# A change to a kernel

A Trainium2 kernel in raw Bass. Each change is traced through the code before it is run; then its result is given, and at the end why.

## The inputs

From the reference program:

~~~python
D_MODEL = 1024
BATCH = 1
SEQ = 1024
DEPTH = 1
SSM_WIDTH = D_MODEL // 2
SSM_GROUP = 16
SSM_GROUPS = SSM_WIDTH // SSM_GROUP
SSM_STATE = 64
N_HEADS = 8
HEAD_DIM = 64
ATTN_WIDTH = N_HEADS * HEAD_DIM
KV_DIM = HEAD_DIM
IDX_HEADS = 4
IDX_DIM = 64
INDEX_TOPK = 256
Q_BLOCK = 128
N_BRANCH = 2
D_FF = -(-8 * D_MODEL // (3 * 256)) * 256
RMS_EPS = 1e-6
DT_MIN = 1e-3
DT_MAX = 1e-1
IN_SIZES = (SSM_WIDTH, ATTN_WIDTH, KV_DIM, KV_DIM, IDX_HEADS * IDX_DIM, IDX_DIM, IDX_HEADS, N_BRANCH * D_MODEL)
IN_COLS = sum(IN_SIZES)
IN_SPLITS = tuple(int(s) for s in np.cumsum(IN_SIZES)[:-1])
DEPTH_2 = 2
SSD_HEAD_DIM = 64
SSD_WIDTH = D_MODEL
SSD_HEADS = SSD_WIDTH // SSD_HEAD_DIM
SSD_GROUPS = 4
SSD_STATE = 128
SSD_CONV = 4
SSD_CHUNK = 128
SSD_CONV_CH = SSD_WIDTH + 2 * SSD_GROUPS * SSD_STATE
DA_QK_DIM = 64
DA_V_DIM = 128
DA_HEADS = D_MODEL // DA_V_DIM
DA_QK_WIDTH = DA_HEADS * 2 * DA_QK_DIM
DA_WIDTH = DA_HEADS * DA_V_DIM
REL_BUCKETS = 32
REL_MAX_DIST = 128
def setup_inputs(seed=0):
    out = dict(first_inputs(seed))
    for name, value in second_inputs(seed + 1).items():
        if name != "x":
            out[name + "_2"] = value
    return out
def setup_inputs(seed=0):
    import zlib
    import numpy as np
    out = dict(_drawn_inputs(seed))
    spreads = {}
    factors = {'norm1_g': 3.127,
     'A_re': 8.0,
     'B_re': 3.105,
     'B_im': 3.172,
     'C_re': 3.15,
     'C_im': 3.205,
     'b_glu': 8.0,
     'q_norm_g': 8.0,
     'k_norm_g': 8.0,
     'idx_k_norm_g': 6.019}
    for name, (base, spread) in spreads.items():
        noise = np.random.default_rng([zlib.crc32(name.encode()), seed]).standard_normal(out[name].shape)
        drawn = base * np.exp(spread * noise) if base else spread * noise
        out[name] = __import__('jax').numpy.asarray(drawn.astype(out[name].dtype))
    for name, factor in factors.items():
        out[name] = (out[name] * factor).astype(out[name].dtype)
    return out
~~~

## The kernel

This version passes the check below. Parts that the changes do not touch are left out, as marked.

~~~python
from contextlib import ExitStack
import numpy as np
import concourse.bass as bass
from concourse import mybir
from concourse.alu_op_type import AluOpType as ALU
F32 = mybir.dt.float32
F32R = mybir.dt.float32r
U32 = mybir.dt.uint32
ACT = mybir.ActivationFunctionType
AX = mybir.AxisListType
P = 128
L = 1024
D = 1024
TT = L // P
KD = D // P
NC = 512
EPS = 1e-6
DMA = 16
HUGE = 1e30
class Place:
# ... lines 21 to 38 left out
            def _(pool):
                for first, end in runs:
                    pool.sem_clear(range(first, end))
    def sb(self, name, shape, dt=F32):
        return self.ctx.enter_context(self.nc.sbuf_tensor(f"{self.tag}_{name}", shape, dt))
    def ps(self, name, shape, dt=F32):
        return self.ctx.enter_context(self.nc.psum_tensor(f"{self.tag}_{name}", shape, dt))
    def sem(self, name):
        sem = self.ctx.enter_context(self.nc.semaphore(f"{self.tag}_{name}"))
        self.numbers.append(sem.num)
        return sem
# ... lines 50 to 53 left out
        self.eng, self.sem, self.base, self.n = eng, sem, 0, 0
# ... lines 55 to 62 left out
    def turn(self, r, per):
        self.start, self.per = self.base + self.n, per
        self.base, self.n = self.start + r * per, 0
    def end(self, turns):
        assert self.n == self.per, (self.n, self.per)
        self.base, self.n = self.start + turns * self.per, 0
PASSES = ((0, 0), (0, 1), (1, 0))
def split_product(pe, out, lhs, rhs, steps, start=True, stop=True):
# ... lines 71 to 93 left out
            def _(pool):
                pool.memset(ident[:, :], 0.0).then_inc(zero, 1)
                pool.wait_ge(zero, 1)
                pool.affine_select(out=ident[:, :], in_=ident[:, :], compare_op=ALU.not_equal, fill=1.0,
                                   base=0, pattern=[[-1, P]], channel_multiplier=1).then_inc(made, 1)
                pool.wait_ge(made, 1)
# ... lines 100 to 110 left out
        summed = pl.sem("squares_summed")
        mean = pl.sem("mean_ready")
        root = pl.sem("root_ready")
        inv = pl.sem("inverse_ready")
        scaled = pl.sem("rows_scaled")
        turned = pl.sem("rows_transposed")
# ... lines 117 to 124 left out
                def body(t, s, r):
                    sp.wait_ge(scaled, t + 1)
                    sp.dma_start(xin[:, s, :], x[bass.ds(t * P, P), :]).then_inc(ld[s], DMA)
# ... lines 128 to 162 left out
                def body(t, s, r):
                    pool.wait_ge(hi, t + 1)
                    pool.tensor_tensor(XT[:, 1, :, bass.ds(t * P, P)], xg[:, s, :, :],
                                       XT[:, 0, :, bass.ds(t * P, P)].bitcast(F32), ALU.subtract).then_inc(stored, 1)
# ... lines 167 to 170 left out
                def body(t, s, r):
                    pe.wait_ge(scaled, t + 3)
                    pe.wait_ge(gained, t + 1)
                    for k in range(KD):
                        last = pe.transpose(pT[:, s, k, :], xs[:, s, k * P:(k + 1) * P], ident[:, :])
                    last.then_inc(turned, 1)
                pairs(pe, TT, body)
def project(nc, tag, XT, segments):
    G, B = 8, 4
    with Place(nc, tag) as pl:
        w = pl.sb("w", [P, 2, KD, NC])
        ws = pl.sb("ws", [P, 2, 2, KD, NC], F32R)
        stage = pl.sb("stage", [P, B, NC])
        acc = pl.ps("acc", [P, B, NC])
        w_ld = [pl.sem(f"w_loaded{s}") for s in range(2)]
        rounded = pl.sem("w_rounded")
        split = pl.sem("w_split")
        out_st = pl.store_sem("out_stored")
        staged = pl.sem("stage_free")
        summed = pl.sem("group_summed")
        moved = pl.sem("group_moved")
# ... lines 192 to 201 left out
            def _(sp):
                def body(c, s, r, col, width, seg):
                    sp.wait_ge(split, c + 1)
                    sp.dma_start(w[:, s, :, :width],
                                 seg[0].rearrange("(k p) n -> p k n", p=P)[:, :, bass.ds(col, width)]).then_inc(w_ld[s], DMA)
                each(sp, body)
# ... lines 208 to 260 left out
    K = W.shape[0]
    KP = K // (2 * P)
    Av = AT.rearrange("(i k p) t -> i p k t", p=P, k=2)
    Wv = W.rearrange("(i k p) n -> i p k n", p=P, k=2)
# ... lines 265 to 271 left out
        acc = pl.ps("acc", [P, TT, NC])
        ld = [pl.sem(f"item_loaded{s}") for s in range(2)]
        res_ld = pl.store_sem("residual_loaded")
        rounded = pl.sem("item_rounded")
        split = pl.sem("item_split")
        used = pl.sem("item_used")
        summed = pl.sem("tile_summed")
        added = pl.sem("tile_added")
        out_st = pl.store_sem("out_stored")
# ... lines 281 to 299 left out
                    def body(k, i, s, before, first, last):
                        sp.wait_ge(split, i + 1)
                        sp.dma_start(a[:, s, :, :], Av[bass.ds(k, 1)].rearrange("i p k t -> (i p) k t")).then_inc(ld[s], DMA)
                        sp.dma_start(w[:, s, :, :], Wv[bass.ds(k, 1), :, :, h * NC:(h + 1) * NC].rearrange(
                            "i p k n -> (i p) k n")).then_inc(ld[s], DMA)
# ... lines 305 to 327 left out
                    def body(k, i, s, before, first, last):
                        act.wait_ge(ld[s], (before + 1) * 2 * DMA)
                        act.wait_ge(used, i + 1)
                        act.activation(sa[:, s, 0, :, :], a[:, s, :, :], ACT.Copy)
                        act.activation(sw[:, s, 0, :, :], w[:, s, :, :], ACT.Copy).then_inc(rounded, 1)
# ... lines 333 to 336 left out
                def body(k, i, s, before, first, last):
                    dve.wait_ge(rounded, i + 1)
                    dve.tensor_tensor(sa[:, s, 1, :, :], a[:, s, :, :], sa[:, s, 0, :, :].bitcast(F32), ALU.subtract)
                    dve.tensor_tensor(sw[:, s, 1, :, :], w[:, s, :, :], sw[:, s, 0, :, :].bitcast(F32),
                                      ALU.subtract).then_inc(split, 1)
# ... lines 342 to 359 left out
    F = Wg.shape[1]
    CW = 2 * P
    chunks, G = F // CW, 4
# ... lines 363 to 366 left out
        ws = pl.sb("ws", [P, 2, 2, 2, KD, CW], F32R)
        sil = pl.sb("sil", [P, 2, NC])
        h = pl.sb("h", [P, 2, NC])
        acc = pl.ps("acc", [P, 2, 2, NC])
        w_ld = [pl.sem(f"w_loaded{s}") for s in range(2)]
        rounded = pl.sem("w_rounded")
        passed = pl.sem("passed")
        split = pl.sem("w_split")
        summed = pl.sem("group_summed")
        silu_done = pl.sem("silu_done")
        gated = pl.sem("group_gated")
        out_st = pl.sem("out_stored")
# ... lines 379 to 381 left out
            def _(sp):
                def body(c, s, r):
                    sp.wait_ge(split, c + 1)
                    sp.dma_start(w[:, s, 0, :, :], Wgv[:, :, bass.ds(c * CW, CW)]).then_inc(w_ld[s], DMA)
                    sp.dma_start(w[:, s, 1, :, :], Wuv[:, :, bass.ds(c * CW, CW)]).then_inc(w_ld[s], DMA)
                pairs(sp, chunks, body)
# ... lines 388 to 437 left out
    G = 2 * KD
# ... lines 439 to 442 left out
        part = pl.sb("part", [P, 2, 2, NC])
        m = pl.sb("m", [P, 2, NC])
        acc = pl.ps("acc", [P, 2, 2, NC])
        in_ld = pl.sem("inputs_loaded")
        g_ld = [pl.sem(f"gates_loaded{s}") for s in range(2)]
        summed = pl.sem("group_summed")
        gated = pl.sem("group_gated")
        merged = pl.sem("group_merged")
        out_st = pl.store_sem("out_stored")
# ... lines 452 to 493 left out
S_GROUPS, S_CH, S_N = 32, 16, 64
S_J = S_GROUPS // 2
S_T = 8
S_C = L // S_T
S_W = S_GROUPS * S_CH
# ... lines 499 to 507 left out
        E = pl.sb("E", [P, 2, S_J, S_C])
# ... lines 509 to 673 left out
            def _(pool):
                pool.memset(MT[:, :, :], 0.0).then_inc(pl_pool, 1)
                pool.wait_ge(pl_pool, 1)
        made = pl.sem("group_made")
        moved = pl.sem("group_moved")
        shifted = pl.sem("kernels_shifted")
        acc = pl.ps("acc", [P, 8, 4, P])
# ... lines 681 to 717 left out
            def _(sp):
                sp.wait_ge(moved, len(groups))
                for s in range(S_T):
                    sp.dma_start(MT[s * S_CH:(s + 1) * S_CH, :, s * S_CH:P],
                                 K16[:, :, 0:P - s * S_CH]).then_inc(shifted, DMA)
                sp.wait_ge(shifted, S_T * DMA)
# ... lines 724 to 735 left out
            def _(sp):
                sp.dma_start(dsk[:, :], prm["D_skip"].partition_broadcast(P)).then_inc(d_ld, DMA)
            @block.gpsimd
            def _(pool):
                pool.wait_ge(d_ld, DMA)
                pool.tensor_tensor(uc[:, :, :], uc[:, :, :], dsk[:, :].unsqueeze(1).to_broadcast([P, S_T, S_W]),
                                   ALU.mult).then_inc(skip, 1)
                pool.wait_ge(skip, 1)
# ... lines 744 to 755 left out
            def _(act):
                for n in range(8):
                    act.wait_ge(win, n + 1)
                    i = n % 4
                    act.activation(w[:, n // 4, 4 * i:4 * i + 4, :], acc[:, n, :, :], ACT.Copy).then_inc(w_mv, 1)
# ... lines 761 to 790 left out
        yT = t1_yT = pl.sb("yT", [P, 4, L])
# ... lines 792 to 803 left out
        out_st = pl.store_sem("out_stored")
        with nc.Block() as block:
            @block.sync
            def _(sp):
                sp.dma_start(wg[:, :, :], prm["w_glu"].rearrange("(k p) n -> p k n", p=P)).then_inc(glu_ld, DMA)
                sp.dma_start(bg[:, :], prm["b_glu"].rearrange("(k p) -> p k", p=P),
                             allow_slow_non_contiguous=True).then_inc(glu_ld, DMA)
# ... lines 811 to 873 left out
A_H, A_D = 8, 64
I_H = 4
TOPK = 256
Q0, K0, V0, QI0, KI0, WI0 = 512, 1024, 1088, 1152, 1408, 1472
GONE = -3e38
UNSEEN = -1e37
def mask_at(qb):
    return P * (qb * (qb + 1) // 2)
def sparse_prepare(nc, tag, p1, gains, F, V, wi, ident):
    R = WI0 + I_H - Q0
    NH = A_H + 2
    with Place(nc, tag) as pl:
# ... lines 886 to 898 left out
        inv = pl.sem("inverse_ready")
        scaled = pl.sem("rows_scaled")
        turned = pl.sem("rows_transposed")
        stored = pl.sem("features_stored")
        chain = pl.sem("dve")
        with nc.Block() as block:
# ... lines 905 to 912 left out
                def body(t, s, r):
                    sp.wait_ge(scaled, t + 1)
                    sp.dma_start(row[:, s, :], p1[bass.ds(t * P, P), Q0:Q0 + R]).then_inc(ld[s], DMA)
# ... lines 916 to 928 left out
            def _(act):
                def body(t, s, r):
                    act.wait_ge(ld[s], (r + 1) * DMA)
                    act.wait_ge(turned, t + 1)
# ... lines 933 to 935 left out
                    act.activation(wi[:, bass.ds(t, 1), :], row[:, s, WI0 - Q0:R].unsqueeze(1), ACT.Copy,
                                   scale=I_H ** -0.5 * A_D ** -0.5).then_inc(copied, 1)
# ... lines 938 to 941 left out
            def _(dve):
# ... lines 943 to 947 left out
                def body(t, s, r):
# ... lines 949 to 952 left out
                    dve.tensor_scalar(st[:, s, 1, :], st[:, s, 0, :], 1.0 / A_D, EPS, ALU.mult, ALU.add).then_inc(mean, 1)
                    dve.wait_ge(root, t + 1)
                    dve.reciprocal(st[:, s, 3, :], st[:, s, 2, :]).then_inc(inv, 1)
                    dve.wait_ge(inv, t + 1)
                    dve.wait_ge(turned, t + 1)
                    dve.wait_ge(copied, t + 1)
                    for q0, n, c, o in ((0, A_H, 0, 0), (A_H, 1, K0 - Q0, 4), (A_H, 1, K0 - Q0, 4.5),
                                        (A_H + 1, 1, KI0 - Q0, 7), (A_H + 1, 1, KI0 - Q0, 7.5)):
                        dst = xs[:, s, :, :].rearrange("p a b -> p (a b)")[:, int(o * P):int(o * P) + n * A_D]
                        last = dve.tensor_tensor(dst.rearrange("p (h d) -> p h d", d=A_D),
                                                 row[:, s, c:c + n * A_D].rearrange("p (h d) -> p h d", d=A_D),
                                                 st[:, s, 3, q0:q0 + n].unsqueeze(2).to_broadcast([P, n, A_D]), ALU.mult)
                    last.then_inc(scaled, 1)
                    dve.wait_ge(turned, t + 3)
                    dve.tensor_tensor(F[:, :, bass.ds(t * P, P)], pT[:, s, :, :],
                                      gc[:, :].unsqueeze(2).to_broadcast([P, 8, P]), ALU.mult).then_inc(stored, 1)
                    if s == 1:
                        link.end(TT // 2)
                pairs(dve, TT, body)
            @block.tensor
            def _(pe):
                pe.sem_inc(turned, 2)
                def body(t, s, r):
                    pe.wait_ge(scaled, t + 3)
                    pe.wait_ge(stored, t + 1)
                    for k in range(8):
# ... lines 979 to 992 stand in the diff
        scored = pl.sem("block_scored")
        hid = pl.sem("unseen_hidden")
# ... lines 995 to 1010 stand in the diff
                            n = min(NC, (qb + 1) * P - c)
# ... lines 1012 to 1030 stand in the diff
                def score_block(b):
                    qb = blocks[b]
                    w = (qb + 1) * P
                    for h in range(I_H):
                        dve.wait_ge(relu, b * I_H + h + 1)
                        out, one = score[:, b % 2, 0:w], wi[:, qb, h:h + 1]
                        if h == 0:
# ... lines 1038 to 1051 stand in the diff
                    link(dve.max(top[:, :], sc))
                    link(dve.match_replace(wk, top[:, :], sc, GONE))
                    turns = TOPK // 8 - 1
                    with dve.Fori(0, turns) as r:
                        link.turn(r, 2)
                        link(dve.max(top[:, :], wk))
                        dve.sem_inc(passed, 1)
                        link(dve.match_replace(wk, top[:, :], wk, GONE))
                    link.end(turns)
                    m = M[:, mask_at(qb):mask_at(qb) + w]
                    link(dve.tensor_tensor(m, wk, sc, ALU.is_equal))
# ... lines 1063 to 1068 stand in the diff
                for qb in range(FIRST):
# ... lines 1070 to 1097 stand in the diff
        expd = pl.sem("exp_done")
        turned = pl.sem("exp_transposed")
        moved = pl.sem("exp_moved")
        summed = pl.sem("values_summed")
        inv = pl.sem("inverse_ready")
        normed = pl.sem("output_normed")
        o_tr = pl.sem("output_transposed")
        o_mv = pl.sem("output_moved")
# ... lines 1106 to 1211 stand in the diff
XB2 = X2 + G2 * N2
def conv_silu(nc, tag, tile0, tiles, xbcT, cw, cb, ident, featT, tok):
    with Place(nc, tag) as pl:
        x = pl.sb("x", [P, 2, CONV - 1 + L])
        y = pl.sb("y", [P, 2, L])
        f = pl.sb("f", [P, 2, L])
# ... lines 1218 to 1220 left out
        pT = pl.ps("pT", [P, 2, TT, P])
        w_ld = pl.sem("weights_loaded")
# ... lines 1223 to 1227 left out
        turned = pl.sem("transposed")
        moved = pl.sem("moved")
        out_st = pl.store_sem("out_stored")
        free = pl.sem("outputs_free")
        copies = 1 + (featT is not None)
        with nc.Block() as block:
            @block.sync
            def _(sp):
                rows = slice(tile0 * P, (tile0 + tiles) * P)
                for k in range(CONV):
                    sp.dma_start(w[:, :, k], cw[k, rows].rearrange("(c p) -> p c", p=P),
                                 allow_slow_non_contiguous=True).then_inc(w_ld, DMA)
                sp.dma_start(b[:, :], cb[rows].rearrange("(c p) -> p c", p=P),
                             allow_slow_non_contiguous=True).then_inc(w_ld, DMA)
                def body(c, s, r):
                    sp.wait_ge(conved, c + 1)
                    sp.dma_start(x[:, s, CONV - 1:], xbcT[bass.ds((tile0 + c) * P, P), :]).then_inc(ld[s], DMA)
                pairs(sp, tiles, body)
            @block.vector
            def _(dve):
# ... lines 1248 to 1250 left out
                dve.wait_ge(w_ld, (CONV + 1) * DMA)
                link = Link(dve, chain)
                def body(c, s, r):
# ... lines 1254 to 1259 left out
                    for k in range(1, CONV):
                        ins = dve.scalar_tensor_tensor(y[:, s, :], x[:, s, k:k + L], w[:, bass.ds(c, 1), k], y[:, s, :],
# ... lines 1262 to 1264 left out
                        else:
                            ins.then_inc(conved, 1)
# ... lines 1267 to 1304 left out
def ssd_mixer(nc, tag, dt, xbt, bcT, z, prm, ident, yT):
# ... lines 1306 to 1308 left out
    with Place(nc, tag) as pl:
        tri = pl.sb("tri", [P, P])
        neg = pl.sb("neg", [P, P])
# ... lines 1312 to 1380 left out
            def _(pe):
                pe.wait_ge(made, 5)
                pe.wait_ge(a_in, 1)
                pe.matmul(ps0[:, 0, :], tri[:, :], p2[A0], start=True, stop=True, skip_group_check=True).then_inc(sums, 1)
                pe.matmul(ps0[:, 1, :], ones[:, :], p2[A0], start=True, stop=True, skip_group_check=True).then_inc(sums, 1)
        X = pl.sb("X", [P, 2, X2 + G2 * N2])
# ... lines 1387 to 1416 left out
        yo = pl.sem("off_diagonal_ready")
# ... lines 1418 to 1426 left out
        yn = pl.sem("normed")
        tr = pl.sem("transposed")
        ev = pl.sem("features_moved")
        out_st = pl.store_sem("out_stored")
# ... lines 1431 to 1583 left out
D_H, D_QK, D_V = 8, 64, 128
# ... lines 1585 to 1587 left out
SKEW = 3 * P
def bucket_one_hot():
    rel = 2 * P - 1 - np.arange(SKEW)
# ... lines 1591 to 1602 left out
        rows = pl.sb("rows", [P, D_H, SKEW])
# ... lines 1604 to 1606 left out
        acc = pl.ps("acc", [P, 2, NC])
# ... lines 1608 to 1611 left out
        ready = pl.sem("row_ready")
        moved = pl.sem("row_moved")
# ... lines 1614 to 1616 left out
        expd = pl.sem("exps_ready")
# ... lines 1618 to 1650 left out
            def _(pe):
                pe.wait_ge(wided, 1)
                for h in range(D_H):
                    if h >= 2:
                        pe.wait_ge(moved, h - 1)
                    pe.matmul(acc[:, h % 2, 0:SKEW], wide[:, h, :], oh[:, :], start=True, stop=True).then_inc(ready, 1)
            @block.scalar
            def _(act):
                for h in range(D_H):
                    act.wait_ge(ready, h + 1)
                    act.activation(rows[:, h, :], acc[:, h % 2, 0:SKEW], ACT.Copy).then_inc(moved, 1)
                act.wait_ge(dot, 1)
                act.activation(ls[:, 2:4], ls[:, 0:2], ACT.Exp).then_inc(expd, 1)
def diff_attend(nc, tag, qkT, vg, near, far, lam, subln, ident, yT):
    N = 2 * TT
    with Place(nc, tag) as pl:
        raw = pl.sb("raw", [P, 4, L])
        X = pl.sb("X", [P, 2, 6, L], F32R)
        VG = pl.sb("VG", [P, 2, 2, TT, D_V])
        B = pl.sb("B", [P, 2, L])
        S = pl.sb("S", [P, 2, 2, L])
        E = pl.sb("E", [P, 2, 2, L])
        W = pl.sb("W", [P, 2, L])
        ET = pl.sb("ET", [P, 2, TT, P])
        mx = pl.sb("mx", [P, 2, 2, 4])
# ... lines 1676 to 1680 left out
        pS = pl.ps("pS", [P, 2, 2, NC])
        pE = pl.ps("pE", [P, TT, P])
        pO = pl.ps("pO", [P, 2, NC])
        raw_ld = pl.sem("raw_loaded")
        vg_ld = [pl.sem(f"values_loaded{s}") for s in range(2)]
        w_ld = pl.sem("weight_loaded")
        x_hi = pl.sem("hi_parts_ready")
        x_sub = pl.sem("lo_of_queries")
        x_split = pl.sem("parts_ready")
# ... lines 1690 to 1692 left out
        passed_sp = pl.sem("passed_sync")
        passed_pool = pl.sem("passed_pool")
        dots = pl.sem("logits_ready")
        masked = pl.sem("logits_biased")
        neg = pl.sem("negated")
        expd = pl.sem("exp_done")
        inv = pl.sem("weights_ready")
        half = pl.sem("second_half_weighted")
        comb = pl.sem("halves_combined")
        turned = pl.sem("turned")
        moved = pl.sem("moved")
        summed = pl.sem("values_summed")
# ... lines 1705 to 1714 left out
        out_st = pl.store_sem("out_stored")
# ... lines 1716 to 1762 left out
                def store(h):
                    pool.wait_ge(h_mv, 2 * h + 3)
                    pool.dma_start(yT[bass.ds(h * P, P), :], YT[:, :, :].rearrange("p a b -> p (a b)")).then_inc(out_st, DMA)
                    pool.wait_ge(out_st, (h + 1) * DMA)
                    pool.sem_inc(yt_free, 1)
# ... lines 1768 to 1941 left out
                def move(h, qb):
                    m = h * TT + qb
                    act.wait_ge(turned, m + 3)
                    act.wait_ge(summed, m + 1)
                    act.activation(ET[:, qb % 2, 0:qb + 1, :], pE[:, 0:qb + 1, :], ACT.Copy).then_inc(moved, 1)
# ... lines 1947 to 1975 left out
R_H, R_D = 16, 128
R_W = R_H * R_D
LEVELS = 7
# ... lines 1979 to 1983 left out
def linear_recurrence(nc, tag, qfT, ig, lower, masks, norm_w, ident, yT):
    K = LEVELS + 1
    C = TT
    assert K == C
    with Place(nc, tag) as pl:
# ... lines 1989 to 1993 left out
        F = pl.sb("F", [P, 2, L])
        V = pl.sb("V", [P, 2, C, R_D])
        G = pl.sb("G", [P, 2, C, R_D])
# ... lines 1997 to 2014 left out
        pO = pl.ps("pO", [P, 2, NC])
        pS = pO[:, :, 2 * R_D:3 * R_D]
# ... lines 2017 to 2052 left out
            def _(act):
                act.wait_ge(l_in, 1)
                act.activation(lw[:, 0:2, :], lw[:, 0:2, :], ACT.Exp).then_inc(l_ex, 1)
# ... lines 2056 to 2062 left out
        ds = pl.sem("exponents_ready")
# ... lines 2064 to 2085 left out
        out_st = pl.sem("out_stored")
        passed_sp = pl.sem("passed_sync")
# ... lines 2088 to 2102 left out
        with nc.Block() as block:
# ... lines 2104 to 2248 left out
            def _(act):
                act.sem_inc(sqd, 2)
                def body(n, s, r, steps):
# ... lines 2252 to 2260 left out
                    for j in range(K):
# ... lines 2262 to 2280 left out
                        if B:
# ... lines 2282 to 2284 left out
                            act.activation(junk[:, j % 2, :], pO[:, j % 2, 0:R_D], ACT.Square,
                                           accum_out=hs[:, sb, 0, j:j + 1]).then_inc(sqd, 1)
# ... lines 2287 to 2314 left out
def norm_tokens(nc, tag, x, g, out):
    with Place(nc, tag) as pl:
# ... lines 2317 to 2323 left out
        summed = pl.sem("squares_summed")
        mean = pl.sem("mean_ready")
        root = pl.sem("root_ready")
        inv = pl.sem("inverse_ready")
        scaled = pl.sem("rows_scaled")
        out_st = pl.store_sem("out_stored")
        y_free = pl.sem("y_free")
        with nc.Block() as block:
            @block.sync
            def _(sp):
                sp.dma_start(gb[:, :], g.partition_broadcast(P)).then_inc(g_ld, DMA)
                def body(t, s, r):
                    sp.wait_ge(scaled, t + 1)
                    sp.dma_start(xin[:, s, :], x[bass.ds(t * P, P), :]).then_inc(ld[s], DMA)
                pairs(sp, TT, body)
            @block.scalar
            def _(act):
                def body(t, s, r):
                    act.wait_ge(ld[s], (r + 1) * DMA)
                    act.wait_ge(inv, t + 1)
                    act.activation(sq[:, s, :], xin[:, s, :], ACT.Square, accum_out=st[:, s, 0:1]).then_inc(summed, 1)
# ... lines 2345 to 2348 left out
            def _(dve):
                dve.sem_inc(scaled, 2)
                dve.sem_inc(inv, 2)
                dve.wait_ge(g_ld, DMA)
                def body(t, s, r):
                    dve.wait_ge(summed, t + 1)
                    dve.tensor_scalar(st[:, s, 1:2], st[:, s, 0:1], 1.0 / D, EPS, ALU.mult, ALU.add).then_inc(mean, 1)
                    dve.wait_ge(root, t + 1)
                    dve.reciprocal(st[:, s, 3:4], st[:, s, 2:3]).then_inc(inv, 1)
                    dve.wait_ge(inv, t + 3)
# ... lines 2359 to 2363 left out
            def _(pool):
                pool.sem_inc(y_free, 2)
                def body(t, s, r):
                    pool.wait_ge(scaled, t + 3)
                    pool.dma_start(out[bass.ds(t * P, P), :], y[:, s, :]).then_inc(out_st, DMA)
                    pool.wait_ge(out_st, (t + 1) * DMA)
                    pool.sem_inc(y_free, 1)
# ... lines 2371 to 2375 left out
def build_program(nc, a, out):
    def scratch(name, *shape):
        return nc.dram_tensor(name, shape, F32, kind="Internal").ap()
    p1 = scratch("first_projection", L, WI0 + I_H)
    gT = scratch("gates", 2 * D, L)
    ysT, yaT, mT = scratch("y_ssm", S_W, L), scratch("y_att", A_H * A_D, L), scratch("merged", D, L)
    x1, hT, x2 = scratch("x1", L, D), scratch("hidden", a["w_ffn_gate"].shape[2], L), scratch("x2", L, D)
# ... lines 2383 to 2385 left out
    yT, x3 = scratch("y_even", 2 * D, L), scratch("x3", L, D)
    qfT, ig = scratch("q_f", 2 * R_W, L), scratch("i_g", L, 2 * R_W)
    yhT, x4 = scratch("y_odd", R_W, L), scratch("x4", L, D)
    with ExitStack() as ctx:
        ident = ctx.enter_context(nc.sbuf_tensor("ident", [P, P], F32))
        make_identity(nc, ident)
        def layer_input(tag, x, g, projections):
            with Place(nc, tag) as pl:
                XT = pl.sb("XT", [P, 2, KD, L], F32R)
                norm_to_features(nc, tag + "_norm", x, g, XT, ident)
                projections(XT)
        w = a["w_in"][0]
# ... lines 2398 to 2417 stand in the diff
                    lambda XT: swiglu_up(nc, "up", XT, a["w_ffn_gate"][0], a["w_ffn_up"][0], hT))
        reduce_tokens(nc, "down", hT, a["w_ffn_down"][0], x1, x2)
        e = a["even_w_in_2"][0]
        def even(XT):
            project(nc, "even", XT, (
                (e[:, Z_AT:XBC_AT], z, False, ACT.Silu),
                (e[:, GATE_AT:GATE_AT + D], vg[:, D:2 * D], False, ACT.Silu),
                (e[:, XBC_AT:DT_AT], xbcT, True, ACT.Copy),
                (e[:, QK_AT:V_AT], qkT, True, ACT.Copy),
                (e[:, V_AT:GATE_AT], vg[:, 0:D], False, ACT.Copy),
                (e[:, DT_AT:QK_AT], dt, False, ACT.Copy)))
        layer_input("l1", x2, a["norm_w_2"][0], even)
        conv_silu(nc, "cx", 0, X2 // P, xbcT, a["conv_w_2"][0], a["conv_b_2"][0], ident, None, xbt)
        conv_silu(nc, "cb", X2 // P, 2 * G2, xbcT, a["conv_w_2"][0], a["conv_b_2"][0], ident, bcT, xbt)
# ... lines 2432 to 2472 left out
~~~

## The check

Each version is built for the chip and then run in the instruction-level simulator with its race detector on. The run must end, and the outputs must be finite and agree with the reference within bounds. A version can fail by a data race, a semaphore race, a deadlock, NaN or inf, wrong values, a read of memory that it has not written, or a refusal by the build. The simulator fills memory that was never written with NaN and refuses most reads of bytes that still belong to an earlier tile.

## Change 1, to the kernel above

~~~diff
--- before.py
+++ after.py
@@ -979,14 +979,25 @@
                         last = pe.transpose(pT[:, s, k, :], xs[:, s, k, :], ident[:, :])
                     last.then_inc(turned, 1)
                 pairs(pe, TT, body)
-def sparse_masks(nc, tag, F, wi, M):
+def masks_and_gates(nc, tag, F, wi, M, XT, Wg, gT):
     FIRST = TOPK // P
+    CW, G, B = 2 * P, 4, 4
+    chunks = Wg.shape[1] // CW
+    blocks = list(range(FIRST, TT))
+    NB = len(blocks)
+    looped = 4
+    assert 0 < chunks - looped <= NB - 2 and (chunks - looped) % 2 == 0
+    Wv = Wg.rearrange("(k p) n -> p k n", p=P)
     with Place(nc, tag) as pl:
-        rel = pl.sb("rel", [P, 2, L])
+        rel = pl.sb("rel", [P, I_H, L])
         score = pl.sb("score", [P, 2, L])
         work = pl.sb("work", [P, L])
         top = pl.sb("top", [P, 8])
+        w = pl.sb("w", [P, 2, KD, CW])
+        ws = pl.sb("ws", [P, 2, 2, KD, CW], F32R)
+        stage = pl.sb("stage", [P, B, NC])
         acc = pl.ps("acc", [P, 2, 2, NC])
+        g_acc = pl.ps("g_acc", [P, B, NC])
         ready = pl.sem("product_ready")
         relu = pl.sem("relu_done")
         used = pl.sem("relu_used")
@@ -995,16 +1006,54 @@
         found = pl.sem("block_masked")
         chain = pl.sem("dve")
         passed = pl.sem("passed")
+        passed_sp = pl.sem("passed_sync")
         zeroed = pl.sem("zeroed")
         causal = pl.sem("causal_made")
-        blocks = list(range(FIRST, TT))
+        w_ld = [pl.sem(f"w_loaded{s}") for s in range(2)]
+        rounded = pl.sem("w_rounded")
+        split = pl.sem("w_split")
+        summed = pl.sem("group_summed")
+        moved = pl.sem("group_moved")
+        staged = pl.sem("stage_free")
+        out_st = pl.sem("out_stored")
+        def in_turn(eng, score_of, gates_of):
+            for b in range(min(3, NB)):
+                score_of(b)
+            for c in range(chunks - looped):
+                gates_of(c, c % 2)
+                if c + 3 < NB:
+                    score_of(c + 3)
+            pairs(eng, looped, lambda c, s, r: gates_of(c + chunks - looped, s))
         with nc.Block() as block:
+            @block.sync
+            def _(sp):
+                def load(c, s):
+                    sp.dma_start(w[:, s, :, :], Wv[:, :, bass.ds(c * CW, CW)]).then_inc(w_ld[s], DMA)
+                def store(c):
+                    for g in range(G):
+                        sp.wait_ge(moved, c * G + g + 1 + B)
+                        sp.sem_inc(passed_sp, 1)
+                        sp.dma_start(gT[bass.ds(c * CW + (g // 2) * P, P), (g % 2) * NC:(g % 2 + 1) * NC],
+                                     stage[:, g % B, :]).then_inc(out_st, DMA)
+                        sp.wait_ge(out_st, (c * G + g + 1) * DMA)
+                        sp.sem_inc(staged, 1)
+                load(0, 0)
+                load(1, 1)
+                def body(c, s, r):
+                    sp.wait_ge(split, c + 1)
+                    sp.sem_inc(passed_sp, 1)
+                    load(c + 2, s)
+                    store(c)
+                pairs(sp, chunks - 2, body)
+                store(chunks - 2)
+                store(chunks - 1)
             @block.tensor
             def _(pe):
-                i = 0
-                for qb in blocks:
+                pe.sem_inc(summed, 2 * G)
+                def score_of(b):
+                    qb = blocks[b]
                     for h in range(I_H):
-                        rows, s = slice((h % 2) * A_D, (h % 2 + 1) * A_D), h % 2
+                        rows, s, i = slice((h % 2) * A_D, (h % 2 + 1) * A_D), h % 2, b * I_H + h
                         if i >= 2:
                             pe.wait_ge(relu, i - 1)
                         for c in range(0, (qb + 1) * P, NC):
@@ -1012,19 +1061,31 @@
                             mm = pe.matmul(acc[:, s, c // NC, 0:n], F[rows, 5 + h // 2, qb * P:(qb + 1) * P],
                                            F[rows, 7, c:c + n], start=True, stop=True)
                         mm.then_inc(ready, 1)
-                        i += 1
+                def gates_of(c, s):
+                    pe.wait_ge(split, c + 1)
+                    for g in range(G):
+                        m, h = g // 2, g % 2
+                        pe.wait_ge(moved, c * G + g + 1)
+                        split_product(pe, g_acc[:, g, :], lambda p, k: ws[:, s, p, k, m * P:(m + 1) * P],
+                                      lambda p, k: XT[:, p, k, h * NC:(h + 1) * NC], range(KD)).then_inc(summed, 1)
+                in_turn(pe, score_of, gates_of)
             @block.scalar
             def _(act):
-                i = 0
-                for qb in blocks:
-                    w = (qb + 1) * P
+                act.sem_inc(moved, B)
+                def score_of(b):
+                    w = (blocks[b] + 1) * P
                     for h in range(I_H):
-                        act.wait_ge(ready, i + 1)
-                        if i >= 2:
-                            act.wait_ge(used, i - 1)
-                        act.activation(rel[:, h % 2, 0:w], acc[:, h % 2, :, :].rearrange("p a b -> p (a b)")[:, 0:w],
+                        act.wait_ge(ready, b * I_H + h + 1)
+                        if b:
+                            act.wait_ge(used, (b - 1) * I_H + h + 1)
+                        act.activation(rel[:, h, 0:w], acc[:, h % 2, :, :].rearrange("p a b -> p (a b)")[:, 0:w],
                                        ACT.Relu).then_inc(relu, 1)
-                        i += 1
+                def gates_of(c, s):
+                    for g in range(G):
+                        act.wait_ge(summed, c * G + g + 1 + 2 * G)
+                        act.wait_ge(staged, c * G + g + 1)
+                        act.activation(stage[:, g, :], g_acc[:, g, :], ACT.Sigmoid).then_inc(moved, 1)
+                in_turn(act, score_of, gates_of)
             @block.vector
             def _(dve):
                 link = Link(dve, chain)
@@ -1038,14 +1099,14 @@
                             ins = dve.tensor_scalar(out, rel[:, 0, 0:w], one, None, ALU.mult)
                         else:
                             dve.wait_ge(used, b * I_H + h)
-                            ins = dve.scalar_tensor_tensor(out, rel[:, h % 2, 0:w], one, out, ALU.mult, ALU.add)
+                            ins = dve.scalar_tensor_tensor(out, rel[:, h, 0:w], one, out, ALU.mult, ALU.add)
                         ins.then_inc(used, 1)
                     dve.wait_ge(used, (b + 1) * I_H)
                     dve.sem_inc(scored, 1)
                 score_block(0)
                 for b, qb in enumerate(blocks):
                     w = (qb + 1) * P
-                    if b + 1 < len(blocks):
+                    if b + 1 < NB:
                         score_block(b + 1)
                     dve.wait_ge(hid, b + 1)
                     sc, wk = score[:, b % 2, 0:w], work[:, 0:w]
@@ -1063,6 +1124,20 @@
                     dve.tensor_scalar(m, m, -HUGE, None, ALU.mult).then_inc(found, 1)
             @block.gpsimd
             def _(pool):
+                def split_chunk(c):
+                    s = c % 2
+                    pool.wait_ge(w_ld[s], (c // 2 + 1) * DMA)
+                    if c >= 2:
+                        pool.wait_ge(summed, G * c + G)
+                    pool.tensor_copy(ws[:, s, 0], w[:, s]).then_inc(rounded, 1)
+                    pool.wait_ge(rounded, c + 1)
+                    pool.tensor_tensor(ws[:, s, 1], w[:, s], ws[:, s, 0].bitcast(F32), ALU.subtract).then_inc(split, 1)
+                def hide(b):
+                    qb = blocks[b]
+                    pool.wait_ge(scored, b + 1)
+                    d = score[:, b % 2, qb * P:(qb + 1) * P]
+                    pool.affine_select(out=d, in_=d, compare_op=ALU.is_ge, fill=UNSEEN, base=0, pattern=[[-1, P]],
+                                       channel_multiplier=1).then_inc(hid, 1)
                 n = mask_at(FIRST)
                 pool.memset(M[:, 0:n], 0.0).then_inc(zeroed, 1)
                 pool.wait_ge(zeroed, 1)
@@ -1070,28 +1145,39 @@
                     m = M[:, mask_at(qb) + qb * P:mask_at(qb) + (qb + 1) * P]
                     pool.affine_select(out=m, in_=m, compare_op=ALU.is_ge, fill=-HUGE, base=0, pattern=[[-1, P]],
                                        channel_multiplier=1).then_inc(causal, 1)
-                for b, qb in enumerate(blocks):
-                    pool.wait_ge(scored, b + 1)
-                    d = score[:, b % 2, qb * P:(qb + 1) * P]
-                    pool.affine_select(out=d, in_=d, compare_op=ALU.is_ge, fill=UNSEEN, base=0, pattern=[[-1, P]],
-                                       channel_multiplier=1).then_inc(hid, 1)
+                hide(0)
+                split_chunk(0)
+                hide(1)
+                split_chunk(1)
+                for c in range(2, chunks):
+                    if c < NB:
+                        hide(c)
+                    split_chunk(c)
                 pool.wait_ge(causal, FIRST)
 def sparse_attend(nc, tag, F, V, M, ident, yT):
     PAIRS = A_H // 2
     N = 2 * TT
     with Place(nc, tag) as pl:
-        qs = pl.sb("qs", [P, L])
-        S = pl.sb("S", [P, 2, L])
+        raw = pl.sb("raw", [P, 2, L])
+        X = pl.sb("X", [P, 2, 2, L], F32R)
+        K = pl.sb("K", [P, 2, L], F32R)
+        S = pl.sb("S", [P, 4, L])
         E = pl.sb("E", [P, 2, L])
         ET = pl.sb("ET", [P, 2, TT, P])
-        mx = pl.sb("mx", [P, 2, 4])
+        mx = pl.sb("mx", [P, 4, 4])
         o = pl.sb("o", [P, 2, P])
         yo = pl.sb("yo", [P, L])
         pS = pl.ps("pS", [P, 2, 2, NC])
-        pE = pl.ps("pE", [P, 2, 4, P])
+        pE = pl.ps("pE", [P, TT, P])
         pO = pl.ps("pO", [P, 2, NC])
-        q_in = pl.sem("queries_staged")
+        raw_ld = pl.sem("queries_loaded")
+        k_hi = pl.sem("hi_of_keys")
+        k_split = pl.sem("keys_split")
+        x_hi = pl.sem("hi_of_queries")
+        x_lo = pl.sem("lo_of_queries")
+        x_split = pl.sem("queries_split")
         passed = pl.sem("passed")
+        passed_sp = pl.sem("passed_sync")
         dots = pl.sem("logits_ready")
         masked = pl.sem("logits_masked")
         neg = pl.sem("negated")
@@ -1106,106 +1192,155 @@
         yo_free = pl.sem("yo_free")
         out_st = pl.store_sem("out_stored")
         with nc.Block() as block:
+            @block.sync
+            def _(sp):
+                def body(h, s, r):
+                    sp.wait_ge(x_split, h + 1)
+                    sp.sem_inc(passed_sp, 1)
+                    for rows in (slice(0, A_D), slice(A_D, P)):
+                        for a in range(2):
+                            sp.dma_start(raw[rows, a:a + 1, :], F[a * A_D:(a + 1) * A_D, bass.ds(h, 1), :]).then_inc(raw_ld, DMA)
+                pairs(sp, PAIRS, body)
             @block.gpsimd
             def _(pool):
                 pool.sem_inc(yo_free, 1)
-                with pool.Fori(0, PAIRS) as hp:
-                    pool.wait_ge(dots, (hp + 1) * N)
-                    pool.tensor_copy(qs[:, :].unsqueeze(1), F[:, bass.ds(hp, 1), :]).then_inc(q_in, 1)
-                    pool.wait_ge(o_mv, (hp + 1) * TT)
-                    pool.dma_start(yT[bass.ds(hp * P, P), :], yo[:, :]).then_inc(out_st, DMA)
-                    pool.wait_ge(out_st, (hp + 1) * DMA)
+                pool.sem_inc(x_split, 1)
+                pool.wait_ge(k_hi, 1)
+                pool.tensor_tensor(K[:, 1, :], F[:, 4, :], K[:, 0, :].bitcast(F32), ALU.subtract).then_inc(k_split, 1)
+                pool.wait_ge(k_split, 1)
+                def subtract(h, s):
+                    pool.wait_ge(x_hi, h + 1)
+                    pool.tensor_tensor(X[A_D:P, s, :, :], raw[A_D:P, :, :], X[A_D:P, s, :, :].bitcast(F32),
+                                       ALU.subtract).then_inc(x_lo, 1)
+                    pool.wait_ge(x_lo, h + 1)
+                    pool.sem_inc(x_split, 1)
+                def body(h, s, r):
+                    subtract(h, s)
+                    pool.wait_ge(o_mv, (h + 1) * TT + 1)
+                    pool.dma_start(yT[bass.ds(h * P, P), :], yo[:, :]).then_inc(out_st, DMA)
+                    pool.wait_ge(out_st, (h + 1) * DMA)
                     pool.sem_inc(yo_free, 1)
+                pairs(pool, PAIRS, body)
             @block.tensor
             def _(pe):
-                pe.sem_inc(dots, N)
                 pe.sem_inc(turned, 2)
                 pe.sem_inc(summed, 2)
                 pe.sem_inc(o_tr, 2)
-                with pe.Fori(0, PAIRS) as hp:
+                pe.wait_ge(k_split, 1)
+                def body(h, s, r):
                     def logits(i):
-                        n, qb, a = hp * N + i, i // 2, i % 2
-                        rows = slice(a * A_D, (a + 1) * A_D)
+                        n, qb, a = h * N + i, i // 2, i % 2
                         pe.wait_ge(masked, n + 1)
                         for c in range(0, (qb + 1) * P, NC):
                             k = min(NC, (qb + 1) * P - c)
-                            mm = pe.matmul(pS[:, a, c // NC, 0:k], qs[rows, qb * P:(qb + 1) * P], F[rows, 4, c:c + k],
-                                           start=True, stop=True)
+                            for part in range(2):
+                                mm = pe.matmul(pS[:, a, c // NC, 0:k], X[:, s, a, qb * P:(qb + 1) * P], K[:, part, c:c + k],
+                                               start=part == 0, stop=part == 1)
                         mm.then_inc(dots, 1)
-                    def output(i):
-                        n, qb, a = hp * N + i, i // 2, i % 2
-                        pe.wait_ge(expd, n + 3)
+                    def turn(i):
+                        n, qb, a = h * N + i, i // 2, i % 2
+                        pe.wait_ge(expd, n + 5)
                         pe.wait_ge(moved, n + 1)
                         for c in range(qb + 1):
-                            mm = pe.transpose(pE[:, c // 4, c % 4, :], E[:, a, c * P:(c + 1) * P], ident[:, :])
+                            mm = pe.transpose(pE[:, c, :], E[:, a, c * P:(c + 1) * P], ident[:, :])
                         mm.then_inc(turned, 1)
+                    def values(i):
+                        n, qb, a = h * N + i, i // 2, i % 2
                         pe.wait_ge(moved, n + 2)
-                        pe.wait_ge(normed, n + 1)
+                        pe.wait_ge(normed, n + 3)
+                        if a == 1:
+                            pe.wait_ge(o_mv, h * TT + qb + 1)
                         for c in range(qb + 1):
                             mm = pe.matmul(pO[:, a, 0:A_D], ET[:, a, c, :], V[:, c, :], start=c == 0, stop=c == qb)
                         mm.then_inc(summed, 1)
                     def turn_output(qb):
-                        m = hp * TT + qb
-                        pe.wait_ge(normed, hp * N + 2 * qb + 4)
+                        pe.wait_ge(normed, h * N + 2 * qb + 6)
                         pe.transpose(pO[:, 1, P:2 * P], o[:, qb % 2, :], ident[:, :]).then_inc(o_tr, 1)
-                    pe.wait_ge(q_in, hp + 1)
+                    pe.wait_ge(x_split, h + 2)
                     logits(0)
-                    for i in range(N):
-                        if i + 1 < N:
-                            logits(i + 1)
-                        output(i)
-                        if i % 2 == 1:
-                            turn_output(i // 2)
+                    logits(1)
+                    for i in range(N + 1):
+                        if i + 2 < N:
+                            logits(i + 2)
+                        if i:
+                            values(i - 1)
+                        if i % 2 and i >= 3:
+                            turn_output((i - 3) // 2)
+                        if i < N:
+                            turn(i)
+                    turn_output(TT - 1)
+                pairs(pe, PAIRS, body)
             @block.vector
             def _(dve):
                 dve.sem_inc(masked, 2)
-                dve.sem_inc(normed, 2)
-                dve.sem_inc(moved, 1)
-                with dve.Fori(0, PAIRS) as hp:
+                dve.sem_inc(normed, 4)
+                dve.sem_inc(o_mv, 1)
+                def body(h, s, r):
                     def mask(i):
-                        n, qb, a = hp * N + i, i // 2, i % 2
-                        w = (qb + 1) * P
-                        dve.wait_ge(dots, n + 1 + N)
+                        n, qb, a = h * N + i, i // 2, i % 2
+                        w, v = (qb + 1) * P, mx[:, i % 4, :]
+                        dve.wait_ge(dots, n + 1)
                         dve.wait_ge(expd, n + 1)
                         dve.sem_inc(passed, 1)
-                        dve.tensor_tensor_reduce(S[:, a, 0:w], pS[:, a, :, :].rearrange("p a b -> p (a b)")[:, 0:w],
+                        dve.tensor_tensor_reduce(S[:, i % 4, 0:w], pS[:, a, :, :].rearrange("p a b -> p (a b)")[:, 0:w],
                                                  M[:, mask_at(qb):mask_at(qb) + w], A_D ** -0.5, GONE, ALU.add, ALU.max,
-                                                 mx[:, a, 0:1]).then_inc(masked, 1)
+                                                 v[:, 0:1]).then_inc(masked, 1)
                         dve.wait_ge(masked, n + 3)
-                        dve.tensor_scalar(mx[:, a, 1:2], mx[:, a, 0:1], -1.0, None, ALU.mult).then_inc(neg, 1)
-                    def finish(i):
-                        n, qb, a = hp * N + i, i // 2, i % 2
-                        dve.wait_ge(turned, n + 3)
-                        dve.tensor_copy(ET[:, a, 0:qb + 1, :], pE[:, :, :, :].rearrange("p a b c -> p (a b) c")[:, 0:qb + 1, :]
-                                        ).then_inc(moved, 1)
-                        dve.reciprocal(mx[:, a, 3:4], mx[:, a, 2:3]).then_inc(inv, 1)
+                        dve.tensor_scalar(v[:, 1:2], v[:, 0:1], -1.0, None, ALU.mult).then_inc(neg, 1)
+                    def norm(i):
+                        n, qb, a = h * N + i, i // 2, i % 2
+                        v = mx[:, i % 4, :]
+                        dve.wait_ge(expd, n + 5)
+                        dve.reciprocal(v[:, 3:4], v[:, 2:3]).then_inc(inv, 1)
                         dve.wait_ge(inv, n + 1)
                         dve.wait_ge(summed, n + 3)
-                        dve.wait_ge(o_tr, hp * TT + qb + 1)
-                        dve.tensor_scalar(o[:, qb % 2, a * A_D:(a + 1) * A_D], pO[:, a, 0:A_D], mx[:, a, 3:4], None,
+                        dve.wait_ge(o_tr, h * TT + qb + 1)
+                        dve.tensor_scalar(o[:, qb % 2, a * A_D:(a + 1) * A_D], pO[:, a, 0:A_D], v[:, 3:4], None,
                                           ALU.mult).then_inc(normed, 1)
-                        if a == 1:
-                            dve.wait_ge(o_tr, hp * TT + qb + 3)
-                            if qb == 0:
-                                dve.wait_ge(yo_free, hp + 1)
-                            dve.tensor_copy(yo[:, qb * P:(qb + 1) * P], pO[:, 1, P:2 * P]).then_inc(o_mv, 1)
+                    def move_output(qb):
+                        dve.wait_ge(o_tr, h * TT + qb + 3)
+                        if qb == 0:
+                            dve.wait_ge(yo_free, h + 1)
+                        dve.tensor_copy(yo[:, qb * P:(qb + 1) * P], pO[:, 1, P:2 * P]).then_inc(o_mv, 1)
                     mask(0)
-                    for i in range(N):
+                    for i in range(N + 1):
                         if i + 1 < N:
                             mask(i + 1)
-                        finish(i)
+                        if i:
+                            norm(i - 1)
+                        if i % 2 and i >= 3:
+                            move_output((i - 3) // 2)
+                    move_output(TT - 1)
+                pairs(dve, PAIRS, body)
             @block.scalar
             def _(act):
-                act.sem_inc(expd, 2)
-                with act.Fori(0, PAIRS) as hp:
-                    for i in range(N):
-                        n, qb, a = hp * N + i, i // 2, i % 2
+                act.sem_inc(expd, 4)
+                act.sem_inc(moved, 1)
+                act.activation(K[:, 0, :], F[:, 4, :], ACT.Copy).then_inc(k_hi, 1)
+                def round_queries(h, s):
+                    act.wait_ge(raw_ld, (h + 1) * 4 * DMA)
+                    act.activation(X[:, s, :, :], raw[:, :, :], ACT.Copy).then_inc(x_hi, 1)
+                def body(h, s, r):
+                    def exps(i):
+                        n, qb, a = h * N + i, i // 2, i % 2
                         w = (qb + 1) * P
                         act.wait_ge(neg, n + 1)
                         act.wait_ge(turned, n + 1)
                         act.wait_ge(normed, n + 1)
-                        act.activation(E[:, a, 0:w], S[:, a, 0:w], ACT.Exp, bias=mx[:, a, 1:2],
-                                       accum_out=mx[:, a, 2:3]).then_inc(expd, 1)
+                        act.activation(E[:, a, 0:w], S[:, i % 4, 0:w], ACT.Exp, bias=mx[:, i % 4, 1:2],
+                                       accum_out=mx[:, i % 4, 2:3]).then_inc(expd, 1)
+                    def move(i):
+                        n, qb, a = h * N + i, i // 2, i % 2
+                        act.wait_ge(turned, n + 3)
+                        act.wait_ge(summed, n + 1)
+                        act.activation(ET[:, a, 0:qb + 1, :], pE[:, 0:qb + 1, :], ACT.Copy).then_inc(moved, 1)
+                    round_queries(h, s)
+                    exps(0)
+                    for i in range(N):
+                        if i + 1 < N:
+                            exps(i + 1)
+                        move(i)
+                pairs(act, PAIRS, body)
 CONV = 4
 H2, P2, G2, N2 = 16, 64, 4, 128
 X2 = H2 * P2
@@ -2398,20 +2533,19 @@
         def first(XT):
             project(nc, "in", XT, (
                 (w[:, 0:2 * NC], p1[:, 0:2 * NC], False, ACT.Copy),
-                (w[:, WI0 + I_H:], gT, True, ACT.Sigmoid),
                 (w[:, 2 * NC:WI0 + I_H], p1[:, 2 * NC:WI0 + I_H], False, ACT.Copy)))
+            with Place(nc, "att") as pl:
+                F = pl.sb("F", [P, 8, L])
+                V = pl.sb("V", [P, TT, A_D])
+                wi = pl.sb("wi", [P, TT, I_H])
+                M = pl.sb("M", [P, mask_at(TT)])
+                sparse_prepare(nc, "ap", p1, (a["q_norm_g"][0], a["k_norm_g"][0], a["idx_k_norm_g"][0]), F, V, wi, ident)
+                masks_and_gates(nc, "am", F, wi, M, XT, w[:, WI0 + I_H:], gT)
+                sparse_attend(nc, "aa", F, V, M, ident, yaT)
         layer_input("l0", a["x"][0], a["norm1_g"][0], first)
         s5 = {n: a[n] for n in ("A_re", "A_im", "B_re", "B_im", "C_re", "C_im")}
         s5.update({n: a[n][0] for n in ("log_dt", "D_skip", "w_glu", "b_glu")})
         s5_branch(nc, "s5", p1, s5, ident, ysT)
-        with Place(nc, "att") as pl:
-            F = pl.sb("F", [P, 8, L])
-            V = pl.sb("V", [P, TT, A_D])
-            wi = pl.sb("wi", [P, TT, I_H])
-            M = pl.sb("M", [P, mask_at(TT)])
-            sparse_prepare(nc, "ap", p1, (a["q_norm_g"][0], a["k_norm_g"][0], a["idx_k_norm_g"][0]), F, V, wi, ident)
-            sparse_masks(nc, "am", F, wi, M)
-            sparse_attend(nc, "aa", F, V, M, ident, yaT)
         merge_branches(nc, "merge", ysT, yaT, a["w_proj_ssm"][0], a["w_proj_attn"][0], gT, mT)
         reduce_tokens(nc, "out1", mT, a["w_out"][0], a["x"][0], x1)
         layer_input("ffn", x1, a["norm2_g"][0],
~~~

### Trace

**Step 1. Diff, in order.**
- `sparse_masks` becomes `masks_and_gates`. It takes XT, Wg and gT, and defines CW=256, G=4, B=4, looped=4.
- `rel` grows to four slots. New buffers are `w`, `ws`, `stage` and PSUM `g_acc`.
- New semaphores: `passed_sp`, `w_ld[2]`, `rounded`, `split`, `summed`, `moved`, `staged`, `out_st`. `in_turn` interleaves score and gate work.
- A new sync block loads weight chunks and stores `stage` to gT.
- PE and ACT get `score_of` and `gates_of`. ACT pre-raises `moved` by 4, PE `summed` by 8.
- The vector block reads `rel[:, h]` and uses NB.
- The pool block gains `split_chunk` and `hide`, interleaved.
- `sparse_attend` is rewritten: `raw`, `X`, `K`, four S/mx slots, a two-bank `pE`, and a later schedule.
- `build_program` drops the gate segment from `project` and moves the attention part inside `layer_input`.

**Step 2. Constants and space.** Wg is `w[:, 1476:]`, 2048 columns, so chunks=8. FIRST=2, so blocks are 2..7 and NB=6. The assertion reads 0 < 4 <= 4 with 4 even, and holds. SBUF per partition in KiB: XT 64, ident 0.5, F 32, V 2, wi 0.125, M 18, rel 16, score 8, work 4, w 16, ws 32, stage 8, `top` 32 bytes: about 200.7. The Trainium skill's SBUF page gives about 208 usable, so it fits. PSUM: `acc` 4 banks and `g_acc` 4 banks, exactly 8. In `sparse_attend`, pS 4, pE 2 and pO 2 also make 8, and its SBUF sum is near 186 KiB.

**Step 3. Projection.** `first` now writes p1 columns 0..1023 and 1024..1475, all that `sparse_prepare` reads. Segment chunks fall from 7 to 3: a pair and then one narrow chunk. The body of `each` is left out; `even` likewise ends in one narrow chunk.

**Step 4. Score path.** Could ACT overwrite `rel[:, h]` while DVE reads it? For block 1, h=0 it waits `used >= 1`, raised by block 0, h=0. For block 5, h=3 it waits `used >= 20`, block 4's last read. PE at i=2 waits `relu >= 1`, which frees acc slot 0. Both reuses are covered. `hide(b)` waits `scored >= b+1`, as the removed loop did.

**Step 5. Weight loads and split.** The first loads fill slots 0 and 1. Pool's `split_chunk(0)` waits `w_ld[0] >= 16`, copies, waits `rounded >= 1`, then subtracts and raises `split` to 1. SP in turn 0 waits `split >= 1` before `load(2, 0)`, so `w` is free. At c=2 pool waits `summed >= 12`; with the pre-raise of 8, that is the four groups of chunk 0, the last readers of ws slot 0. At c=7 it waits 32 = 8 + 24, the groups of chunks 0..5. Correct. All operands of these pool instructions are in SBUF, so the ban on GpSimd touching PSUM is not met.

**Step 6. `g_acc` counts.** PE waits `moved >= c*4 + g + 1`. With `act.sem_inc(moved, B)`, chunk 0 needs 1..4 and passes at once. Chunk 1, g=0 needs 5, the first real move. Chunk 7, g=3 needs 32 = 4 + 28. That count is consistent with its pre-raise.

**Step 7. `stage` counts.** ACT's gate body is:
`act.wait_ge(summed, c * G + g + 1 + 2 * G)`
`act.wait_ge(staged, c * G + g + 1)`
`act.activation(stage[:, g, :], ..., ACT.Sigmoid).then_inc(moved, 1)`.
For c=0, g=0 it needs `summed >= 9` and `staged >= 1`. The form of the second wait, like that on `moved`, supposes a pre-raise of B=4: slot g at chunk c becomes free after 4(c-1)+g+1 stores. Who raises `staged`?

**Step 8. Writers of `staged`.** The only line is `sp.sem_inc(staged, 1)` in `store`, after `sp.wait_ge(out_st, (c * G + g + 1) * DMA)`. The start of each block:
- SP: `load(0, 0)`, `load(1, 1)`, then `pairs`. No increment.
- PE: `pe.sem_inc(summed, 2 * G)` only.
- ACT: `act.sem_inc(moved, B)` only.
- DVE: `link = Link(dve, chain)`, followed directly by `score_block`; lines 1031 to 1068 are all printed between kernel and diff and hold no such increment.
- Pool: `split_chunk`, `hide`, then memset and selects. None.
The semaphore itself is made by `pl.sem("stage_free")`, whose printed body allocates and records a number without raising it. So `staged` begins at 0.

**Step 9. Running the engines.** ACT finishes scores 0, 1 and 2. These need `used` up to 8 from DVE, which `score_block(0)` and `score_block(1)` supply without gate work. ACT then enters `gates_of(0, 0)`. PE has done chunk 0's groups, so `summed` passes 9, and ACT stands at `staged >= 1`.
SP waits `split >= 1`, issues load 2, enters `store(0)` and waits `moved >= 0 + 0 + 1 + 4 = 5`. `moved` is 4 from the pre-raise, and its fifth increment belongs to the ACT instruction behind the `staged` wait. SP raises `staged` only after that store. The cycle is ACT → SP → ACT.
PE computes chunk 0's four groups and score 3 as far as `relu` permits: i=12 needs `relu >= 11`, i=13 needs 12, both supplied by scores 0..2, and i=14 needs `relu >= 13`, never reached. DVE, in its third block at the latest, wants `relu >= 13` for `score_block(3)`. Pool then stops for lack of `scored` or `summed`. No engine can break the cycle.

**Step 10. Could a loop body supply it?** `pairs` receives only an engine, a count and the body; its lines are left out, but it is not given `staged`. No timing changes the counts, so the hang is certain.

**Step 11. `sparse_attend`, briefly.** Queries: x_split starts at 1, and SP reloads `raw` for h=1 after x_split=2, following both readers. raw_ld reaches 64 per h from four DMAs of 16, matching `(h + 1) * 4 * DMA`. X rows 0..63 hold the high parts and 64..127 the low; K holds the key in both halves, so two matmuls form the whole product. S slot i%4 waits `expd >= n+1` with a pre-raise of 4, the exp of n-4. E waits `turned >= n+1` with a pre-raise of 2, the turn of n-2. These agree.

**Step 12. Weighing.** Space, operands and the other counts show no earlier fault. The one certain failure is the missing initial credit on `staged`, met at the first gate group, before gT gets any data. The forecast is a deadlock among ACT, SP, PE, DVE and pool in `masks_and_gates`.

Verdict before the run: it deadlocks (chance of passing: 3 in 100).

### Result

The version deadlocked.

~~~text
DeadlockException: Deadlock detected!
simulate(): machine quiescent with 23 timeline(s) still parked — deadlock:
  Core 0: ACT waits for SP, SP waits for ACT.
  The program has branches, so an instruction said to be still to come may never run.
  Core 0: ACT is stuck at I-2399 (Activation, kernel.py:1087): am_stage_free (Sem152) is 0 and must be >= 1. SP I-1489 (EventSemaphore, just after kernel.py:1036) would add 1, but comes 4 instructions after I-1476, where SP is stuck; 15 more instructions would add to it.
  Core 0: SP is stuck at I-1476 (EventSemaphore, just before kernel.py:1036): am_group_moved (Sem151) is 4 and must be >= 5. ACT I-2399 (Activation, kernel.py:1087) would add 1, but ACT is stuck at it; 23 more instructions would add to it.
  Core 0: PL is stuck at I-2828 (RegisterMove, just before kernel.py:1139): am_block_scored (Sem138) 
~~~

## Trying a fix

Steps 7 to 9 found it: `am_stage_free` is 0 where ACT needs 1, and `am_group_moved` is 4 where SP needs 5. The repair must supply `B` initial credits; SP, the only later raiser of `staged`, can give them in order. The message is cut at PL.

~~~diff
--- before.py
+++ after.py
@@ -1038,4 +1038,5 @@
                         sp.wait_ge(out_st, (c * G + g + 1) * DMA)
                         sp.sem_inc(staged, 1)
+                sp.sem_inc(staged, B)
                 load(0, 0)
                 load(1, 1)
~~~

Four credits admit the groups of chunk 0. For chunk c, `staged >= 4c + g + 1` then means 4(c - 1) + g + 1 finished stores, so slot g is free, and all increments lie in SP's order. No space is added. The interleaved score, split and store orders show no further cycle. The remaining risk is a fault hidden behind the hang, mainly in the rewritten `sparse_attend` or in left-out helpers; its printed counts agree. Chance of passing: 86 in 100.

The patched version passed the check.

The patched version passed, which confirms that the missing credit was the only fault this check met and that the counts of `sparse_attend` hold in the simulator; it was not run on a chip. The patch cures the fault, adds no order beyond the slot guard the change intended and gives up nothing. That the repair must supply `B` credits was too strict: by the printed counts a single credit would end the hang, each group then waiting for the store of the group before it, and `B` credits are what lets all four slots be filled before the first store; no run tested a smaller number. By the printed lines, `act.sem_inc(staged, B)` beside `act.sem_inc(moved, B)` would serve too; no run tested it.

## Why change 1 failed

A wait above every value that can be reached before it never ends; the rule comes from the code's own counts. Before the change the gates went through `project`, where the left-out lines likely gave its `staged` a credit, and `sparse_masks` had no such ring. A chip would hang as well, since the cycle depends on counts alone; the Trainium skill's page on debugging hangs lists unsatisfiable semaphore waits as a cause.

The trace in hindsight. The forecast of a deadlock was right. Steps 7 to 9 decided it: the wait that presupposes four credits, the search of every engine for an increment, and the cycle between ACT and SP. Step 9 left open whether the pool stops for lack of `scored` or of `summed`; the message names `am_block_scored`, of which `hide(3)` needs 4. Step 10 rested on the unprinted lines of `pairs`; the reported value 0 agrees that nothing there raised `staged`. Step 3 left the body of `each` open and step 11 checked `sparse_attend` behind the hang; the patched version ran through both and passed.

To carry over. When a change adds a ring of buffers guarded by a semaphore that counts freed slots, compare the first wait's threshold with the value at that moment: a wait of the form `c * G + g + 1` with no initial credit hangs when the only increments come after it, and it takes one credit per slot to let every slot be filled before the first is freed. The credit may be a `sem_inc` on that semaphore, or the first round may skip the wait if the later thresholds are one round lower, as `if b:` with `(b - 1) * I_H + h + 1` does for `used`.
